# A change to a kernel

A Trainium2 kernel in raw Bass. Each change is traced through the code before it is run; then its result is given, and at the end why.

## The inputs

From the reference program:

~~~python
D_MODEL = 1024
BATCH = 1
SEQ = 512
DEPTH = 2
N_META = 16
ATT_HEAD_DIM = 64
ATT_HEADS = D_MODEL // ATT_HEAD_DIM
ATT_KV_HEADS = ATT_HEADS // 8
ATT_WIDTH = ATT_HEADS * ATT_HEAD_DIM
ATT_KV_WIDTH = ATT_KV_HEADS * ATT_HEAD_DIM
WINDOW = 128
ATT_BLOCK = 128
ROT_DIM = ATT_HEAD_DIM // 4
ROPE_THETA = 500000.0
M_HEADS = 4
M_V_DIM = D_MODEL // M_HEADS
M_QK_DIM = M_V_DIM // 2
M_WIDTH = M_HEADS * M_V_DIM
M_QK_WIDTH = M_HEADS * M_QK_DIM
CHUNK = 64
CONV_K = 4
MIX_WIDTH = ATT_WIDTH + M_WIDTH
SPLIT_SIZES = (ATT_WIDTH, ATT_KV_WIDTH, ATT_KV_WIDTH, ATT_WIDTH,
               M_QK_WIDTH, M_QK_WIDTH, M_WIDTH, M_HEADS, M_HEADS, M_WIDTH, M_WIDTH)
IN_WIDTH = sum(SPLIT_SIZES)
EPS = 1e-6
NEG = -1e30
N_MEM = 256
NEG_INF = -1e30
Q_BLOCK = 128
DIFF_HEADS = 8
DIFF_QK_DIM = 64
DIFF_V_DIM = 2 * DIFF_QK_DIM
DIFF_QK_WIDTH = 2 * DIFF_HEADS * DIFF_QK_DIM
DIFF_WIDTH = DIFF_HEADS * DIFF_V_DIM
DIL_GROUPS = ((128, 1), (512, 4), (2048, 16))
DIL_HEADS = 4
N_BRANCH = 3
def setup_inputs(seed=0):
    out = dict(first_inputs(seed))
    for name, value in second_inputs(seed + 1).items():
        if name != "x":
            out[name + "_2"] = value
    return out
def setup_inputs(seed=0):
    import zlib
    import numpy as np
    out = dict(_drawn_inputs(seed))
    spreads = {}
    factors = {'norm_g': 6.82,
     'attn_q_norm_g': 8.0,
     'attn_k_norm_g': 8.0,
     'attn_sink': 8.0,
     'mlstm_conv_b': 8.0,
     'mlstm_b_i': 177.5,
     'mlstm_out_norm_g': 8.0,
     'g_norm_2': 4.167,
     'diff_lambda_2': 3.033,
     'g_mem_2': 8.0,
     'g_final_2': 22.687}
    for name, (base, spread) in spreads.items():
        noise = np.random.default_rng([zlib.crc32(name.encode()), seed]).standard_normal(out[name].shape)
        drawn = base * np.exp(spread * noise) if base else spread * noise
        out[name] = __import__('jax').numpy.asarray(drawn.astype(out[name].dtype))
    for name, factor in factors.items():
        out[name] = (out[name] * factor).astype(out[name].dtype)
    return out
~~~

## The kernel

This version passes the check below. Parts that the changes do not touch are left out, as marked.

~~~python
from contextlib import ExitStack
import numpy as np
import concourse.bass as bass
from concourse import mybir
F32 = mybir.dt.float32
BF16 = mybir.dt.bfloat16
F32R = mybir.dt.float32r
ALU = mybir.AluOpType
ACT = mybir.ActivationFunctionType
X = mybir.AxisListType.X
L = 528
ZC = 25720
NM = 16
# ... lines 14 to 42 left out
class Ins:
# ... lines 44 to 46 left out
    def then_inc(self, name, *keys, by=1):
        self.eng.newest = (name, self.eng.sig.n.get(name, 0) + by)
        self.eng.sig.mark(name, (self.eng.newest, *keys), by)
        self.eng.open = False
        if self.real is not None:
            self.real.then_inc(self.eng.sig.sem[name], by)
        return self
class Eng:
    def __init__(self, e, name, sig):
        self.e, self.name, self.sig = e, name, sig
        self.seen, self.open, self.newest = {}, False, None
    def wait_ge(self, *keys):
        for k in keys:
            if self.e is None:
                self.sig.asked.add(k)
            elif self.sig.at[k] is not None:
                name, v = self.sig.at[k]
                if v > self.seen.get(name, 0):
                    self.e.wait_ge(self.sig.sem[name], v)
                    self.seen[name] = v
    def bar(self, name):
# ... lines 68 to 75 left out
    def tensor_tensor(self, o, a, b, op):
        return Ins(self, self.e and self.e.tensor_tensor(o, a, b, op))
# ... lines 78 to 96 left out
    def dma_start(self, o, i):
        return Ins(self, self.e and self.e.dma_start(o, i))
def bars(name):
    return [("bar", name, e) for e in ENGINES]
# ... lines 101 to 136 left out
def sched1():
    units = [[("mv", c, a) for a in range(5)] + [("cv", 2 * c, 0), ("cv", 2 * c + 1, 0)] for c in range(4)]
# ... lines 139 to 164 left out
def stream_plan():
# ... lines 166 to 186 left out
        for st in SCHED2:
# ... lines 188 to 219 left out
def fast_piece(r):
    blk, _, what, x, _ = stream_plan()[r]
    return blk == 2 and what == "in" and x >= 10240
# ... lines 223 to 233 left out
    at, owner, before = {}, [], {}
# ... lines 235 to 237 left out
        waits = []
# ... lines 239 to 256 left out
class Order:
    def __init__(self):
        self.o, self.plan = [], stream_plan()
        self.tasks, self.room, self.at = conversions(), 0, 0
        self.taken = self.converted = self.sq = self.g = self.gr = self.tg = self.sw = self.rot = 0
        self.owed = False
    def put(self, *step):
        self.o.append(step)
        if self.owed and step[0].endswith("ev"):
            self.owed = False
            self.weights()
# ... lines 268 to 275 left out
    def halves(self, n):
        self.room += n
        while self.at < len(self.tasks) and halves_of(self.tasks[self.at]) <= self.room:
            t = self.tasks[self.at]
            self.put(*t)
            self.room -= halves_of(t)
            self.at += 1
            self.converted += 1 if t[0] == "w" else 2 * (t[2] == 6)
# ... lines 284 to 298 left out
    def proj(self, key, nid, T, u, h, last=None):
# ... lines 300 to 306 left out
    def projr(self, key, nid, u, h, k0=0, k1=8):
# ... lines 308 to 367 left out
    def block1(self, l, sums):
        put, nid = self.put, l
        put("bar", ("b1", l))
        st = {"conv": None, "turn": []}
# ... lines 372 to 484 left out
        put("bar", ("att", l))
# ... lines 486 to 489 left out
        put("bar", ("pend", l))
        put("ss0", l)
        put("dex", l, 0)
        for h in range(5):
            if h < 4:
                put("mA", l, h)
            if h < 3:
                if h == 2:
                    put("decload", l, 3)
                put("dex", l, h + 1)
            if h >= 2:
                put("hsc", l, h - 2)
# ... lines 502 to 504 left out
            if h >= 1:
# ... lines 506 to 513 left out
                if h == 4:
                    put("hsc", l, 3)
# ... lines 516 to 530 left out
        add, flush = self.squares(1 + l)
        first = [(self.take(1, l, "out", n, 0), self.take(1, l, "out", n, 1)) for n in range(2)]
        for n in range(8):
            p = first[n] if n < 2 else (self.take(1, l, "out", n, 0), self.take(1, l, "out", n, 1))
# ... lines 535 to 538 left out
            if n == 0:
# ... lines 540 to 543 left out
                put("o1", l, 1, first[1], 0, 8)
# ... lines 545 to 551 left out
            if l == 1 and n == 1:
                put("memprep", 0)
# ... lines 554 to 558 left out
            flush()
            self.norm(2, kv)
        return lambda k: flush() if k == 7 else None
    def block2(self, l):
        put, nid = self.put, 2 + l
# ... lines 564 to 570 stand in the diff
                self.proj(("dqk", l, a), nid, 512, self.unit(2, l, 128 * a), 0, True)
                put("dqkev", l, a)
            elif kind == "v":
                if b == 0:
                    st["u"] = self.unit(2, l, 2048 + 256 * a)
                put("dvmm", l, a, b, st["u"])
# ... lines 577 to 579 left out
            else:
                if a % 2 == 0:
                    st["u"] = self.unit(2, l, 3072 + 128 * a)
                self.proj(("dg", l, a), nid, 512, st["u"], a % 2)
                put("dgev", l, a, self.nsq())
        for x in SCHED2[0]:
            work(*x)
# ... lines 587 to 592 stand in the diff
                work(*x)
            if 0 <= s - 2 < 32:
                put("dB", l, s - 2)
            if 0 <= s - 3 < 32:
                put("dC", l, s - 3, self.nsq())
        put("bar", ("dend", l))
        put("dnorm", l)
        for g in range(3):
            for x, col in enumerate((4096, 5632)):
                for c in range(2):
                    u = self.unit(2, l, col + 512 * g + 256 * c)
# ... lines 604 to 609 stand in the diff
                for h in range(8):
                    put("oT", l, h)
                put("yaspill", l)
                put("bar", ("gend", l))
                put("dtload", l)
# ... lines 615 to 622 left out
            else:
# ... lines 624 to 629 left out
                            self.weights()
                    if x < 2:
                        put("lvp", l, g, x + 2)
                for a in range(4):
# ... lines 634 to 644 stand in the diff
            for h in range(2):
                self.proj(("mq", l, 2 * c + h), nid, 512, u, h)
                put("mqev", l, 2 * c + h)
        def lg(c):
            u = self.unit(2, l, 8704 + 256 * c)
            for h in range(2):
                self.proj(("lg", l, 2 * c + h), nid, 512, u, h)
                put("lgev", l, 2 * c + h, self.nsq(), self.ngr())
        put("lse0", l)
        mq(0)
# ... lines 655 to 663 stand in the diff
            for i in range(4):
                put("pn", l, g, i)
        gr = self.gr
        for x in range(17):
# ... lines 668 to 677 left out
        put("bar", ("eend", l))
# ... lines 679 to 686 left out
        def mg(t):
            if t % 2 == 0:
                st["u"] = self.unit(2, l, 9728 + 128 * t)
            self.proj(("mg", l, t), nid, 512, st["u"], t % 2)
            put("mgev", l, t, self.nsq())
        def gates(bi, c, beside=lambda j: None):
            u = self.unit(2, l, 10240 + 1024 * bi + 256 * c)[0]
            tgs[bi, 2 * c], tgs[bi, 2 * c + 1] = tg = self.ntg(), self.ntg()
            n = self.nsq()
            for j in range(7):
                put("fp", l, bi, c, u, j)
                if j:
                    put("fe", l, bi, c, j - 1, n, *tg)
                    self.halves(1)
                beside(j)
            put("fe", l, bi, c, 6, n, *tg)
            self.halves(2)
        put("fA", l, 1)
        mg(0)
        put("fB", l, 0)
        mg(1)
        put("fC", l, 0)
        put("fA", l, 2)
        mg(2)
        put("fB", l, 1)
# ... lines 712 to 721 stand in the diff
            put("yasp", l, k)
        last = l == 1
        if last:
            put("gbload")
        for c in range(4):
            if c:
                gates(0, c)
# ... lines 729 to 736 left out
            gates(1, c)
# ... lines 738 to 740 left out
            gates(2, c)
# ... lines 742 to 751 left out
            for n in (2 * c, 2 * c + 1):
                p = self.take(2, l, "bm", n)
                for bi in (1, 2):
                    put("br", l, n, bi, p)
                    put("brev", l, n, bi, tgs[bi, n])
# ... lines 757 to 762 stand in the diff
            add, flush = self.squares(3)
        first = []
        for n in range(2):
            first.append(self.take(2, l, "out", n))
            put("o2", l, n, first[n], 0, 6)
        for n in range(8):
            p = first[n] if n < 2 else self.take(2, l, "out", n)
# ... lines 770 to 774 left out
            if not last and n == 1:
                put("memprep", l + 1)
# ... lines 777 to 793 left out
        put("final")
def order():
    m = Order()
    m.put("load")
    m.put("lines")
    m.put("consts")
    add, flush = m.squares(0)
# ... lines 801 to 807 left out
    def first(k):
        add(k)
        if k == 7:
            flush()
    sums = m.block1(0, first)
# ... lines 813 to 817 left out
def program(nc, I, out):
    with ExitStack() as ctx:
# ... lines 820 to 825 left out
        with nc.sbuf_tensor("xT", [128, 8 * L], F32) as XT:
            pass
        xT, xTr = k8(XT[:, :]), k8(sb("xTr", 8 * L, F32R)[:, :])
# ... lines 829 to 832 left out
        with nc.sbuf_tensor("aux", [128, 512], F32) as AUX:
# ... lines 834 to 837 left out
        with nc.sbuf_tensor("cst", [128, S_W + 2 * L], F32) as CR:
# ... lines 839 to 850 left out
        stg = [sb(f"st{i}", 1024)[:, :] for i in range(2)]
        cvh = [sb(f"ch{i}", 1024, F32R)[:, :] for i in range(NCV)]
        cvl = [sb(f"cl{i}", 1024, F32R)[:, :] for i in range(NCV)]
        PS = [ctx.enter_context(nc.psum_tensor(f"ps{i}", [128, 2, 512], F32)) for i in range(4)]
        dline = nc.dram_tensor("bias_lines", (20, LINE), F32, kind="Internal").ap()
        x_dram = nc.dram_tensor("x_spill", (2, 128, 4096), F32, kind="Internal").ap()
# ... lines 857 to 859 left out
        halves = [half_piece(r) for r in range(len(stream_plan()))]
        ring_at, ring_before = weight_ring()
        stage_at, stage_prev = stage_ring()
# ... lines 863 to 876 left out
        def first(l, t):
            return NM if l and t < 8 else 0
# ... lines 879 to 908 left out
        def quarters(u):
            p = [staged(u + h).rearrange("p (k n) -> p k n", k=4) for h in range(2)]
            return p[0][:, :, 0:128], p[0][:, :, 128:256], p[1][:, :, 0:128], p[1][:, :, 128:256]
        S1T = CR[:, 2304:2816].rearrange("p (k n) -> p k n", k=4)
        S2T = AUX[:, :].rearrange("p (k n) -> p k n", k=4)
        def source(u, j):
            a11, a21, a12, a22 = quarters(u)
# ... lines 916 to 923 left out
        xs = z(0, 4096).rearrange("p (a d) -> p a d", a=4)
# ... lines 925 to 1036 left out
        def tensor_program(pe):
# ... lines 1038 to 1063 left out
            def sqp(sid, k, n):
# ... lines 1065 to 1068 left out
                pe.wait_ge(("sqa", sid, k) if sid == 0 or k else ("sqs", sid, 6), ("ones",))
# ... lines 1070 to 1072 left out
            def project(key, T, u, h, last, xof, k0=0, k1=8):
# ... lines 1074 to 1078 left out
                for k in range(k0, k1):
                    wh, wl = (x[:, k % 4, c] for x in piece4(u[k // 4]))
                    xh, xl, there = xof(k)
                    pe.wait_ge(("cl", u[k // 4]), there)
# ... lines 1083 to 1094 left out
            def proj_t(key, ring, nid, n, xof, u, last):
                acquire(key, ring)
                ps = ps1(key)
                for k in range(8):
                    wh, wl = (x[:, k % 4, :] for x in piece4(u[k // 4]))
                    pe.wait_ge(("cl", u[k // 4]), ("hl", nid, 7))
# ... lines 1101 to 1112 left out
            def lvpm(l, g, x, c, r):
                wh, wl = piece4(r)
                pe.wait_ge(("cl", r), ("hph", l, g, x), ("hpl", l, g, x))
# ... lines 1116 to 1140 left out
            def qsum(l, t, n):
# ... lines 1142 to 1253 left out
            def mB(l, h, j, n_):
                key, (o, n) = ("mB", l, h, j), TILES[j]
                acquire(key, "BT" if j % 2 else "BO")
                pe.wait_ge(("ps", l, h), ("mv", l, h), ("mvones", l))
# ... lines 1258 to 1262 left out
            def hn(l, k):
                key = ("hn", l, k)
                acquire(key, "P3" if k % 2 else "P2")
                pe.wait_ge(("hsc", l, k // 2))
# ... lines 1267 to 1271 left out
            def o1(l, n, p, k0, k1):
# ... lines 1273 to 1276 left out
                for k in range(k0, k1):
                    wh, wl = (x[:, k % 8, :] for x in piece8(p[k // 8]))
                    _, yh, yl = y_of(k)
                    pe.wait_ge(("cl", p[k // 8]), ("ys", l, k))
# ... lines 1281 to 1298 left out
            def kvk(l, c, p):
# ... lines 1300 to 1302 left out
                pe.wait_ge(("cl", p), ("meml", l))
# ... lines 1304 to 1307 left out
            def kvv(l, a, x, u):
                key, o = ("kvv", l, a, x), slice(128 * a, 128 * a + 128)
                acquire(key, "BA")
                for k in range(8):
                    wh, wl = (y[:, k % 4, :] for y in piece4(u[k // 4]))
                    pe.wait_ge(("cl", u[k // 4]), ("meml", l))
# ... lines 1314 to 1374 left out
            def eT(l, x, q):
                key, (h, g, is_) = ("eT", l, x), DIL_UNITS[x]
                acquire(key, "BT")
                for i, o, c, w, v in dil_blocks(DIL_UNITS[x]):
                    pe.wait_ge(("pn", l, g, i))
# ... lines 1380 to 1401 left out
            def fB(l, i):
# ... lines 1403 to 1418 left out
            def fp(l, bi, c, u, j):
# ... lines 1420 to 1434 left out
                pe.wait_ge(("cl", u, j))
# ... lines 1436 to 1441 left out
            def br(l, n, bi, p):
# ... lines 1443 to 1446 left out
                for k in range(nk):
                    pe.wait_ge(("cl", p), ("bsrc", l, bi, k))
                    m = mm3(ps1(key), vh[:, k0 + k, :], vl[:, k0 + k, :], sh[:, k, :], sl[:, k, :], k == 0, k == nk - 1)
                m.then_inc("pe_branch", ("full", key), *([("wfree", p)] if bi != 1 else []))
            def o2(l, n, p, k0, k1):
# ... lines 1452 to 1455 left out
                for k in range(k0, k1):
                    pe.wait_ge(("cl", p), ("mgs", l, k))
# ... lines 1458 to 1460 left out
            def turn(n):
                key = ("turn", n)
                acquire(key, "BT")
                pe.wait_ge(("o2e", 1, n))
# ... lines 1465 to 1467 left out
            do = dict(xt=xt, sqp=sqp, proj=proj, projr=projr, mvmm=mvmm, dvmm=dvmm, lvmm=lvmm, lvpm=lvpm, lines=lines, qsum=qsum,
# ... lines 1469 to 1480 left out
        def scalar_program(act):
            def w(r):
                act.wait_ge(("st", r), *ring_before[(r,)])
                act.activation(used(r, conv_of(r)[0]), used(r, staged(r)), ACT.Copy).then_inc("act_whi", ("ch", r))
            def cv(u, j):
                act.wait_ge(*ring_before[u, j])
                act.wait_ge(("st", u + (j > 0)) if j in (0, 2, 5) else ("S", u, j))
                act.activation(product(u, j)[0], source(u, j), ACT.Copy).then_inc("act_whi", ("ch", u, j))
            def tph(l, x):
# ... lines 1490 to 1508 left out
            def xt(k):
                if k % 2:
# ... lines 1511 to 1513 left out
                    act.activation(xT[:, k, 0:16], ps[:, 1, 0:16], ACT.Copy).then_inc(
                        "act_xt", ("free", ("xt", k)), ("xT", k))
            def raw(nid, k):
                act.wait_ge(*([("o1e", 0, k), ("psbfree", 0, 3)] if nid else [("xT", k)]))
                act.activation(RH[k], xT[:, k, :], ACT.Identity, scale=P(f"g1_{nid}", k)).then_inc(
                    "act_raw", ("rawh", nid, k))
            def sqa(sid, k, n):
# ... lines 1521 to 1523 left out
                act.wait_ge(("o1e", sid - 1, k) if sid < 3 else ("o2e", 0, k),
                            *(sqw(n) if k < 2 else [("sqs", sid, min(k, 6) - (k < 7))]))
                act.activation(sq[n % 2][:, 0:L - lo], xT[:, k, lo:L], ACT.Square).then_inc("act_sq", ("sqa", sid, k))
# ... lines 1527 to 1571 left out
            def ropeq(l, t, n):
                act.wait_ge(("qr", l, t), ("full", ("qsum", l, t)))
# ... lines 1574 to 1660 left out
            def dex(l, h):
                act.wait_ge(("decm", l, h), ("g_cc", l))
                for i, (a, n) in enumerate(TILES):
                    e = PSB[h % 3][0:n, roff[i] + a:roff[i] + L]
                    act.activation(e, e, ACT.Exp, bias=CC[0:n, i, h:h + 1]).then_inc("act_decay", ("dex", l, h, i))
# ... lines 1666 to 1686 left out
            def memprep(l):
# ... lines 1688 to 1700 left out
            def dqkev(l, t):
# ... lines 1702 to 1813 left out
            def yasp(l, k):
                act.wait_ge(("ya2", l), *(bars(("eend", l)) if k < 5 else [("full", ("fA", l, 3))]))
                act.activation(YAh[:, k, :], YA2[:, k, :], ACT.Copy).then_inc("act_split", ("yah", l, k))
            def fA(l, i):
                key = ("fA", l, i)
                pv = ps2(key).rearrange("p a (b k) -> p (a b) k", b=2)
                act.wait_ge(("fnm", l, i), *bars(("eend", l)))
# ... lines 1821 to 1827 left out
            def fB(l, i):
                key = ("fB", l, i)
                act.wait_ge(("full", key), *bars(("eend", l)))
# ... lines 1831 to 1862 left out
            do = dict(w=w, sqa=sqa, nrm0=nrm0, nrmh=nrmh, prep=prep, lines=lines, qkev=qkev, qkn=qkn, ropeq=ropeq, swap=swap, xt=xt, raw=raw,
                      vtr=vtr, cvev=cvev, conv=conv, mvev=mvev, agev=agev, m_s=m_s, sA=sA, sB=sB, sC=sC, gr=gr,
                      gra=gra, grt=grt, dex=dex, mB=mB, goev=goev, ggev=ggev, ys=ys, memprep=memprep,
                      memturn=memturn, kvvev=kvvev, dqkev=dqkev, dvev=dvev, dgev=dgev, dA=dA, dB=dB, dC=dC,
                      lqev=lqev, lvev=lvev, lvp=lvp, lS=lS, lse0=lse0, mqev=mqev, lse1=lse1, lgev=lgev, eT=eT,
                      eP=eP, yasp=yasp, fA=fA, fB=fB, mgev=mgev, cv=cv, tph=tph, fe=fe, ybs=ybs, yms=yms, mgs=mgs, turn=turn,
                      osq=osq, bar=act.bar)
            for kind, *a in steps:
                if kind in do:
                    do[kind](*a)
        def vector_program(dve):
            def w(r):
                dve.wait_ge(("ch", r))
# ... lines 1876 to 1895 stand in the diff
                dve.scalar_tensor_tensor(x, x, P(f"g2_{l}", k), rstd[:, 0:512], ALU.mult, ALU.mult).then_inc(
                    "dve_fast", ("tn", l, k))
            def tpc(l, c):
                t2, t3, t1, t4 = TX
                o, a, b = ((t1, t3, t1), (t3, t2, t3), (t2, t2, t1), (t4, t4, t2))[c]
                dve.wait_ge(dve.newest)
                dve.tensor_tensor(o, a, b, ALU.subtract).then_inc("dve_fast", ("tp", l, (2, 1, 0, 3)[c]))
            def tpl(l, x):
                dve.wait_ge(("th", l, x))
                dve.tensor_tensor(TL[x], TX[x], TH[x].bitcast(F32), ALU.subtract).then_inc("dve_fast", ("T", l, x))
            def fe(l, bi, c, e, n, ta, tb):
# ... lines 1907 to 1912 left out
                elif e == 3:
                    dve.wait_ge(("full", key, 3))
                    dve.tensor_tensor(U3, r6, p1, ALU.add).then_inc("dve_fast", ("u3", *key))
                elif e == 4:
                    dve.wait_ge(("full", key, 4), ("u3", *key), *tgw(l, tb))
                    dve.tensor_tensor(h[:, 256:512], r5, U3, ALU.add).then_inc("dve_fast", ("c22", *key))
                elif e == 5:
                    dve.wait_ge(("full", key, 5), *tgw(l, tb))
                    dve.tensor_tensor(h[:, 0:256], r6, p1, ALU.add).then_inc("dve_fast", ("free", key, 1), ("c21", *key))
                elif e == 6:
# ... lines 1923 to 1925 left out
            def load():
# ... lines 1927 to 1930 left out
            def xt(k):
# ... lines 1932 to 1935 left out
                dve.tensor_copy(xT[:, k, 16:L], ps[:, 0, :])
                dve.tensor_copy(xT[:, k, 0:16], ps[:, 1, 0:16]).then_inc("dve_xt", ("free", ("xt", k)), ("xT", k))
            def raw(nid, k):
                dve.wait_ge(("rawh", nid, k), *([("full", ("hn", 0, 7)), ("psbfree", 0, 3)] if nid else []))
                dve.scalar_tensor_tensor(RL[nid][k], xT[:, k, :], P(f"g1_{nid}", k), RH[k].bitcast(F32), ALU.mult,
                                         ALU.subtract).then_inc("dve_raw", ("rawl", nid, k))
# ... lines 1942 to 1957 left out
            def nrm(nid, k):
# ... lines 1959 to 1962 left out
                dve.scalar_tensor_tensor(hnf[:, k, 0:T], xT[:, k, L - T:L], g, rstd[:, 0:T], ALU.mult,
                                         ALU.mult).then_inc("dve_ns", ("ns", nid, k))
            def nrml(nid, k):
                if k % 2 == 0:
                    T = L if nid < 2 else 512
                    dve.wait_ge(("hh", nid, k))
                    dve.tensor_tensor(hl[:, k, 0:T], hnf[:, k, 0:T], hh[:, k, 0:T].bitcast(F32), ALU.subtract).then_inc(
                        "dve_hl", ("hl", nid, k))
            def prep():
# ... lines 1972 to 1984 left out
                dve.tensor_tensor(ifl[:, :], ifs, ifh[:, :].bitcast(F32), ALU.subtract).then_inc("dve_prep")
# ... lines 1986 to 1991 left out
                for l in range(2):
                    dve.scalar_tensor_tensor(P("lam", l), stat[:, 5 + 2 * l:6 + 2 * l], -LAM0[l],
                                             stat[:, 4 + 2 * l:5 + 2 * l], ALU.add, ALU.subtract).then_inc(
                        "dve_prep", *([("tk",)] if l else []))
            def qsum(l, t, n):
                key = ("qsum", l, t)
# ... lines 1998 to 2001 left out
            def rope(l, t, n):
# ... lines 2003 to 2008 left out
            def ropeq(l, t, n):
# ... lines 2010 to 2015 left out
                dve.tensor_tensor(QL[t % 3][:, c], q[:, c], QH[t % 3][:, c].bitcast(F32), ALU.subtract).then_inc(
# ... lines 2017 to 2037 left out
            def vtr(l, g):
                k0, kb = ("vtr0", l), ("vtr", l)
                dve.wait_ge(("v0", l))
                dve.tensor_tensor(VS[64:80, :], ps1(k0)[0:16, 0:128], VS[0:16, :].bitcast(F32), ALU.subtract).then_inc(
                    "dve_v", ("free", k0))
                dve.wait_ge(("vh", l))
                dve.tensor_tensor(VL, ps1(kb).rearrange("p (a d) -> p a d", a=4), VH.bitcast(F32),
                                  ALU.subtract).then_inc("dve_v", ("free", kb), ("v", l))
# ... lines 2046 to 2066 left out
            def m_s(l):
# ... lines 2068 to 2079 left out
                dve.tensor_tensor(P0h, P0h, grow(v2(m0), 16), ALU.subtract).then_inc("dve_meta", ("m_a", l))
                dve.tensor_tensor(v2(e0), sk0, v2(m0), ALU.subtract).then_inc("dve_meta", ("m_b", l))
# ... lines 2082 to 2101 left out
            def sA(l, i):
# ... lines 2103 to 2128 left out
                dve.tensor_tensor(XMr[p][:, :, 32:48], Pb[p][:, :, 0:16], XM[p][:, :, 0:16], ALU.subtract).then_inc(
                    "dve_smax", ("sp", l, i))
            def sB(l, i):
                key, c = ("sB", l, i), 256 if i % 4 == 0 else 512
                dve.wait_ge(("sph", l, i))
                dve.tensor_tensor(PTL[i % 2][:, 0:c], ps2(key)[:, 0, 0:c], PTH[i % 2][:, 0:c].bitcast(F32),
                                  ALU.subtract).then_inc("dve_pt", ("free", key), ("spt", l, i))
            def grf(l, x):
                if x == 0:
                    dve.wait_ge(("g_ln", l))
                    dve.scalar_tensor_tensor(lf, ra, 0.0, rb, ALU.min, ALU.subtract).then_inc("dve_gates")
# ... lines 2140 to 2143 left out
                elif x == 1:
                    dve.tensor_tensor_scan(ra, cst[0:4, S_RS:S_RS + L], lf, 0.0, ALU.mult, ALU.add).then_inc("dve_gates")
                    dve.wait_ge(dve.newest)
                    dve.tensor_tensor(rb, li, ra, ALU.subtract).then_inc("dve_gates", ("g_rb", l))
                elif x < 7:
# ... lines 2149 to 2152 left out
                    dve.tensor_tensor(Rall[i], Rall[i], mr[:, a:L], ALU.subtract).then_inc(
# ... lines 2154 to 2162 left out
            def mA(l, h):
                dve.wait_ge(*bars(("pend", l)))
                for x, (i, a, b) in enumerate(MPARTS):
                    key, n = ("mA", l, h, x), TILES[i][1]
                    e = PSB[h % 3][0:n, roff[i] + a:roff[i] + b]
                    dve.wait_ge(("full", key), ("dex", l, h, i))
# ... lines 2169 to 2184 left out
            def hsc(l, h):
# ... lines 2186 to 2190 left out
                m.then_inc("dve_hsc", ("hsc", l, h))
# ... lines 2192 to 2207 left out
            def ys(l, k):
# ... lines 2209 to 2211 left out
                dve.tensor_tensor(lo[:, o:L], y[:, o:L], hi[:, o:L].bitcast(F32), ALU.subtract).then_inc(
                    "dve_split", ("ys", l, k))
            def o1ev(l, n):
# ... lines 2215 to 2217 left out
                dve.tensor_tensor(x, x, tok(key, OUT_T[l]), ALU.add).then_inc("dve_o1", ("free", key), ("o1e", l, n))
            def sqs(sid, k, ns):
                w, (a, b) = L if sid < 2 else 512, (sq[n % 2] for n in ns)
                dve.wait_ge(("sqa", sid, k), ("sqa", sid, 0) if k == 1 else ("sqs", sid, k - 1))
                dve.tensor_tensor(a[:, 0:w], a[:, 0:w], b[:, 0:w], ALU.add).then_inc("dve_sums", ("sqs", sid, k))
            def memprep(l):
# ... lines 2224 to 2227 left out
            def memturn(l):
# ... lines 2229 to 2237 left out
                dve.tensor_tensor(zr(mem_base[l] + 2048, 2048), z(mem_base[l] + 2048, 2048),
                                  zr(mem_base[l], 2048).bitcast(F32), ALU.subtract).then_inc("dve_mem", ("meml", l))
# ... lines 2240 to 2244 left out
            def dqkev(l, t):
                key, j, m_ = ("dqk", l, t), t % 4, t // 4 % 2
                for e in range(2):
                    (r, other), h = own(e), 2 * j + e
                    free = [("free", key)] if e else []
                    if t < 8:
                        dve.wait_ge(("dqh", l, h, m_))
                        dve.scalar_tensor_tensor(rev(QQl[h % 3][m_][r, :]), blocks(tok(key, 512)[r, :]), 0.125,
                                                 rev(QQ[h % 3][m_][r, :].bitcast(F32)), ALU.mult, ALU.subtract).then_inc(
                            "dve_k", *free, ("dql", l, h, m_))
                    else:
                        kk = KK[h % 3][m_]
                        dve.wait_ge(("dkh", l, h, m_))
                        dve.tensor_tensor(kk[other, :], tok(key, 512)[r, :], kk[r, :].bitcast(F32), ALU.subtract).then_inc(
# ... lines 2259 to 2298 left out
            def dnorm(l):
# ... lines 2300 to 2346 left out
            def lse1(l):
# ... lines 2348 to 2357 left out
                dve.tensor_tensor(LS, LS, M1.unsqueeze(1).to_broadcast([4, 3, 512]), ALU.subtract).then_inc(
# ... lines 2359 to 2376 left out
            def pn(l, g, i):
                if g < 2:
# ... lines 2379 to 2381 left out
                    dve.tensor_tensor(ap, ap, grow(fd[:, x0:x0 + 4], wd), ALU.mult).then_inc("dve_pn", ("pn", l, g, i))
# ... lines 2383 to 2413 left out
            def yasp(l, k):
                dve.wait_ge(("yah", l, k))
                dve.tensor_tensor(YAr[:, k, :], YA2[:, k, :], YAh[:, k, :].bitcast(F32), ALU.subtract).then_inc(
                    "dve_split", ("bsrc", l, 0, k))
            def ybs(l, k):
                dve.wait_ge(("ybh", l, k))
                dve.tensor_tensor(YBr[:, k, :], YB[:, k, :], YBh[:, k, :].bitcast(F32), ALU.subtract).then_inc(
                    "dve_split", ("bsrc", l, 1, k))
            def yms(l, k):
                dve.wait_ge(("ymh", l, k))
                dve.tensor_tensor(YMr[:, k, :], YM[:, k, :], YMh[:, k, :].bitcast(F32), ALU.subtract).then_inc(
                    "dve_split", ("bsrc", l, 2, k))
            def mgs(l, n):
                dve.wait_ge(("mgh", l, n))
                dve.tensor_tensor(MGr[:, n, :], MG[:, n, :], MGh[:, n, :].bitcast(F32), ALU.subtract).then_inc(
# ... lines 2429 to 2438 left out
            def fB(l, i):
                key = ("fB", l, i)
                dve.wait_ge(("full", key), *bars(("eend", l)))
# ... lines 2442 to 2445 left out
            def fC(l, i):
                out_ = ("fC", l, i)
                dve.wait_ge(("full", out_), *bars(("eend", l)))
                dve.tensor_copy(YM[:, :, 128 * i:128 * i + 128], ps1(out_).rearrange("p (h t) -> p h t", h=4)).then_inc(
                    "dve_fB", ("free", out_), ("fym", l, i))
            def mgev(l, t, n):
                key = ("mg", l, t)
                dve.wait_ge(("mgt", l, t), *bars(("eend", l)))
# ... lines 2454 to 2459 left out
            def brev(l, n, bi, tg):
                key, s = ("br", l, n, bi), TG[tg % 4]
                dve.wait_ge(("full", key), ("gt", l, bi, n), *bars(("eend", l)))
# ... lines 2463 to 2465 left out
                    return
                dve.scalar_tensor_tensor(s, s, 1.0, tok(key, 512), ALU.add, ALU.mult).then_inc("dve_br", ("free", key))
                dve.wait_ge(dve.newest, ("mg", l, n, bi - 1))
                dve.tensor_tensor(MG[:, n, :], MG[:, n, :], s, ALU.add).then_inc(
# ... lines 2470 to 2476 stand in the diff
                if n % 2 == 0:
                    key = ("turn", n)
                    dve.wait_ge(("full", key), ("full", ("br", 1, 7, 0)))
                    dve.tensor_copy(OT2[:, :, 128 * n:128 * n + 128], ps1(key).rearrange("p (a t) -> p a t", a=4)).then_inc(
                        "dve_out", ("free", key), ("ot", n))
            def final():
# ... lines 2483 to 2488 left out
            do = dict(w=w, load=load, sqs=sqs, xt=xt, raw=raw, qkev=qkev, vev=vev, gr=gr, nrm=nrm, nrml=nrml, prep=prep, rope=rope, qsum=qsum, ropeq=ropeq, qkn=qkn, swap=swap, vtr=vtr, conv=conv, agev=agev,
                      m_s=m_s, m_t=m_t, m_o=m_o, sA=sA, sB=sB, grf=grf, grt=grt, ss0=ss0, mA=mA, mB=mB, hsc=hsc,
                      ggev=ggev, hn=hn, ys=ys, o1ev=o1ev, memprep=memprep, memturn=memturn, kvk=kvk, dqkev=dqkev,
                      dvev=dvev, dgev=dgev, dA=dA, dA2=dA2, dnorm=dnorm, oT=oT, lqev=lqev, lvev=lvev, lvp=lvp, lS=lS, lse0=lse0,
                      lse1=lse1, lse2=lse2, pn=pn, lgev=lgev, lgm=lgm, eT=eT, eP=eP, yasp=yasp, ybs=ybs, yms=yms,
                      mgs=mgs, fA=fA, fB=fB, fC=fC, mgev=mgev, cv=cv, tpn=tpn, tpc=tpc, tpl=tpl, fe=fe, ymm=ymm, brev=brev, o2ev=o2ev, turn=turn, final=final,
                      bar=dve.bar)
            for kind, *a in steps:
# ... lines 2497 to 2502 stand in the diff
                    pool.tensor_tensor(sq[n % 2], xT[:, k, :], xT[:, k, :], ALU.mult).then_inc("pool_sq", ("sqa", 0, k))
            def nrml(nid, k):
                if k % 2:
                    T = L if nid < 2 else 512
                    pool.wait_ge(("hh", nid, k))
                    pool.tensor_tensor(hl[:, k, 0:T], hnf[:, k, 0:T], hh[:, k, 0:T].bitcast(F32), ALU.subtract).then_inc(
                        "pool_hl", ("hl", nid, k))
            def load():
                pool.memset(rot_all[:, :], 0.0).then_inc("pool_ones", ("rot0",))
            def rope(l, t, n):
                pool.wait_ge(("rotl", n), ("qks", l, t) if t < 8 else ("qkn", l, t))
                c = slice(first(l, t), L)
                pool.tensor_tensor(QF[t % 3][:, c], QF[t % 3][:, c], COS[:, c], ALU.mult).then_inc("pool_rope", ("ropec", l, t))
            def qsum(l, t, n):
# ... lines 2517 to 2521 left out
            def vz(l):
# ... lines 2523 to 2525 left out
            def mvones(l):
                pool.wait_ge(*bars(("b1", l)), ("full", ("q", l, 1)))
                pool.memset(MV[:, :, :, 256:258], 1.0).then_inc("pool_ones", ("mvones", l))
            def pn(l, g, i):
                if g == 2:
                    x0, ap = 16 * g + 4 * i, PD[g][:, i, :, 0:128]
                    pool.wait_ge(("lfw", l))
                    pool.tensor_tensor(ap, ap, grow(fd[:, x0:x0 + 4], 128), ALU.mult).then_inc("pool_pn", ("pn", l, g, i))
# ... lines 2534 to 2537 left out
            def dqkev(l, t):
# ... lines 2539 to 2546 left out
            def dex(l, h):
# ... lines 2548 to 2552 left out
            def hsc(l, h):
                pool.wait_ge(("mss", l, h, 4))
                rsqrt(ssq[:, :, h], 256, ("hss", l, h))
            def memprep(l):
                pool.wait_ge(("ms0", l))
                rsqrt(sm, 1024, ("memr", l))
            def dnorm(l):
                pool.wait_ge(("dss", l, 31))
                rsqrt(ss, 128, ("dsr", l))
# ... lines 2562 to 2568 stand in the diff
        def sync_program(sp):
# ... lines 2570 to 2579 stand in the diff
                sp.dma_start(used(r, staged(r)), used(r, I["stream"][r])).then_inc(
                    f"d_st{stage_at[r]}", ("st", r), by=16)
            def pieces(done):
                while ahead[0] < NP and (stage_prev[ahead[0]] is None or stage_prev[ahead[0]] in done):
                    piece(ahead[0])
                    ahead[0] += 1
            done = set()
            def w(r):
                done.add(r)
                pieces(done)
            def cv(u, j):
                if j == 3:
# ... lines 2592 to 2607 stand in the diff
                sp.dma_start(cst[:, 0:128], I["c_main"][:, 0:128]).then_inc("d_x", by=16)
                sp.dma_start(meta, I["meta"]).then_inc("d_x", by=16)
                for a in range(4):
                    sp.dma_start(xs[:, a, :], I["x"][0, 128 * a:128 * a + 128, :]).then_inc("d_x", by=16)
                sp.dma_start(par[:, 0:n_given], I["params"]).then_inc("d_x", ("x",), by=16)
            def consts():
                pieces(done)
                sp.dma_start(ifs, I["w_if"]).then_inc("d_consts", by=16)
                sp.dma_start(cst[:, S_BD:S_W], I["c_main"][:, C_BD:C_J]).then_inc("d_consts", by=16)
                sp.dma_start(masks, I["c_main"][:, C_MA:C_W]).then_inc("d_consts", by=16)
                sp.dma_start(lambdas, I["lambdas"]).then_inc("d_consts", ("consts",), by=16)
            def linest():
                sp.wait_ge(("tk",), *[("lsb", c) for c in range(0, LINE, 512)])
                sp.dma_start(dline, lsb).then_inc("d_line", ("line",), by=16)
            def grf(l, x):
                if x == 7:
                    sp.wait_ge(("g_rall", l))
                    for i, (a, n) in enumerate(TILES):
                        sp.dma_start(decay[l][:, roff[i] + a:roff[i] + L], Rall[i]).then_inc(
                            "d_dec", *([("dec", l)] if i == 4 else []), by=16)
            def gr(l):
                sp.wait_ge(("gz", l))
                sp.dma_start(ra, gz[4:8, :]).then_inc("d_gf", ("gf", l), by=16)
            def rot(l, t, n):
                c = slice(first(l, t), L)
                q, r = QF[t % 3][:, c], ROT[n % 2][:, c]
                sp.wait_ge(("qks", l, t) if t < 8 else ("qkn", l, t), ("rot0",) if n < 2 else ("rotfree", n - 2))
                for b in (0, 64):
                    sp.dma_start(r[b:b + 8, :], q[b + 8:b + 16, :]).then_inc(f"d_rot{n % 2}", by=16)
                    sp.dma_start(r[b + 8:b + 16, :], q[b:b + 8, :]).then_inc(
                        f"d_rot{n % 2}", *([("rotl", n)] if b else []), by=16)
            def decload(l, h):
                sp.wait_ge(("dec", l), *(bars(("att", l)) if h < 3 else [("psbfree", l, 0)]))
                src = bass.AP(tensor=decay.tensor, offset=(4 * l + h) * 1808, ap=[[0, 128], [1, 1808]])
                sp.dma_start(PSB[h % 3], src).then_inc(f"d_decl{h % 3}", ("decl", l, h), by=16)
            def memload(l):
                sp.wait_ge(("full", ("br", 0, 7, 0)) if l else ("psbfree", 1, 3))
                sp.dma_start(mem_in[l], I["mem_2"][0].rearrange("(a p) d -> p a d", p=128)).then_inc(
                    "d_mem", ("mem", l), by=16)
            def bias(off, h, nh, wd):
                return bass.AP(tensor=dline.tensor, offset=h * LINE + off, ap=[[1, 128], [LINE, nh], [1, wd]])
            def gload(l, h):
# ... lines 2650 to 2653 left out
                sp.dma_start(GT[h % 3].rearrange("p (a j) -> p a j", a=1), bias(0, h, 1, 896)).then_inc(
                    f"d_gt{h % 3}", ("gload", l, h), by=16)
# ... lines 2656 to 2658 left out
            def yaspill(l):
                sp.wait_ge(("yar", l))
                for x in range(4):
                    sp.dma_start(ya_dram[l][:, 1024 * x:1024 * x + 1024], z(12288 + 1024 * x, 1024)).then_inc(
                        "d_ya", *([("yas", l)] if x == 3 else []), by=16)
            def dtload(l):
                sp.wait_ge(*bars(("gend", l)))
                l2 = DIFF_LINE + DIL_LINES[0]
                sp.dma_start(DT[:, :, 0:256], bias(DIFF_LINE + 1, 8, 4, 256)).then_inc("d_dt", by=16)
                sp.dma_start(DT[:, :, 256:384], bias(l2 + 1, 12, 4, 128)).then_inc("d_dt", by=16)
                sp.dma_start(DT[:, :, 384:512], bias(l2 + DIL_LINES[1] + 1, 16, 4, 128)).then_inc(
                    "d_dt", ("dt", l), by=16)
            def yaload(l):
                sp.wait_ge(("yas", l), *bars(("eend", l)))
                sp.dma_start(z(14336, 4096), ya_dram[l]).then_inc("d_ya", ("ya2", l), by=16)
            def gbload():
                sp.wait_ge(("full", ("fC", 1, 3)))
                sp.dma_start(gb, I["gf_row"]).then_inc("d_gb", ("gb",), by=16)
            def final():
                for a in range(4):
                    sp.wait_ge(("fo", a))
                    sp.dma_start(out[0, 128 * a:128 * a + 128, :], OT2[:, a, :]).then_inc("d_out", ("out", a), by=16)
                sp.wait_ge(("out", 3))
            do = dict(w=w, cv=cv, xsp=xsp, xld=xld, load=load, rot=rot, grf=grf, decload=decload, consts=consts, linest=linest, gr=gr, memload=memload, gload=gload,
                      dA=dA, yaspill=yaspill, dtload=dtload, yaload=yaload, gbload=gbload, final=final)
            for kind, *a in steps:
                if kind in do:
                    do[kind](*a)
        programs = (("tensor", tensor_program), ("vector", vector_program), ("scalar", scalar_program),
                    ("gpsimd", gpsimd_program), ("sync", sync_program))
        names = dict(tensor="pe", vector="dve", scalar="act", gpsimd="pool", sync="sp")
# ... lines 2690 to 2710 left out
def _stream(g):
    plan = stream_plan()
# ... lines 2713 to 2715 left out
        def put(k0, w, r0, c0):
            k, c = w.shape[0] // 128, v.shape[2]
            v[:, k0:k0 + k, :] = w[:, c0:c0 + c].reshape(k, 128, c).transpose(1, 0, 2)
# ... lines 2719 to 2830 left out
~~~

## The check

Each version is built for the chip and then run in the instruction-level simulator with its race detector on. The run must end, and the outputs must be finite and agree with the reference within bounds. A version can fail by a data race, a semaphore race, a deadlock, NaN or inf, wrong values, a read of memory that it has not written, or a refusal by the build. The simulator fills memory that was never written with NaN and refuses most reads of bytes that still belong to an earlier tile.

## Change 1, to the kernel above

~~~diff
--- before.py
+++ after.py
@@ -564,7 +564,6 @@
         put("bar", ("b2", l))
         for h in range(3):
             put("gload", l, h)
-        put("xsp", l)
         st = {}
         def work(kind, a, b):
             if kind == "qk":
@@ -587,6 +586,8 @@
         for s in range(35):
             if s < 32:
                 put("dA", l, s)
+                if s % 4 == 2:
+                    put("xsp", l, s // 4)
             if 0 <= s - 1 < 32:
                 put("dA2", l, s - 1)
             for x in SCHED2[1 + s] if 1 + s < len(SCHED2) else []:
@@ -604,6 +605,14 @@
                     for h in range(2):
                         self.proj(("lq", l, g, x, 2 * c + h), nid, 512, u, h)
                         put("lqev", l, g, x, 2 * c + h)
+                        y = 4 * x + 2 * c + h
+                        if g == 1:
+                            put("tpn", l, y)
+                        elif g == 2 and y < 4:
+                            put("tpc", l, y)
+                        elif g == 2 and y < 6:
+                            put("tph", l, 5 - y)
+                            put("tpl", l, 5 - y)
                         if g and x and c + h == 1:
                             put("lvp", l, g, c)
             if g == 0:
@@ -634,11 +643,6 @@
                     put("lvev", l, g, 0, a, self.alt())
             for i in range(4):
                 put("lS", l, g, i)
-                if g < 2:
-                    put("tpn", l, 4 * g + i)
-                elif i:
-                    put("tpc", l, i - 1)
-        put("tpc", l, 3)
         put("bar", ("send", l))
         def mq(c):
             u = self.unit(2, l, 9216 + 256 * c)
@@ -655,9 +659,6 @@
         put("lse1", l)
         mq(1)
         put("lse2", l)
-        for x in range(2):
-            put("tph", l, x)
-            put("tpl", l, x)
         for g in range(3):
             if g == 1:
                 lg(0)
@@ -712,10 +713,14 @@
         mg(3)
         put("fC", l, 1)
         put("fA", l, 3)
-        for x in (2, 3):
-            put("tph", l, x)
-            put("tpl", l, x)
-        gates(0, 0, lambda j: put("fB", l, 2) if j == 3 else None)
+        def first(j):
+            if j == 3:
+                put("fB", l, 2)
+            elif j in (1, 2):
+                put("tph", l, j + 1)
+                put("tpl", l, j + 1)
+        self.halves(2)
+        gates(0, 0, first)
         put("fC", l, 2)
         put("fB", l, 3)
         for k in range(5, 8):
@@ -757,6 +762,7 @@
                 self.weights()
                 if c == 3:
                     put("xld", l, 2 * n - 10, 2 * n - 8)
+        self.room -= 2
         for n in (6, 7):
             put("mgs", l, n)
         if not last:
@@ -1876,20 +1882,9 @@
                 hi, lo = (used(r, x) for x in conv_of(r))
                 dve.tensor_tensor(lo, used(r, staged(r)), hi.bitcast(F32), ALU.subtract).then_inc("dve_wlo", ("cl", r))
             def cv(u, j):
-                a11, a21, a12, a22 = quarters(u)
-                if j == 0:
-                    dve.wait_ge(("st", u), ("st", u + 1), *bars(("eend", stream_plan()[u][1])))
-                    dve.tensor_tensor(S1T, a21, a22, ALU.add).then_inc("dve_wsum", ("S", u, 4))
-                    dve.wait_ge(dve.newest)
-                    dve.tensor_tensor(S2T, S1T, a11, ALU.subtract).then_inc("dve_wsum", ("S", u, 1))
-                elif j == 1:
-                    dve.tensor_tensor(a21, a11, a21, ALU.subtract).then_inc("dve_wsum", ("S", u, 3))
                 hi, lo = product(u, j)
                 dve.wait_ge(("ch", u, j), *([("S", u, j)] if j in (1, 3, 4, 6) else []))
                 dve.tensor_tensor(lo, source(u, j), hi.bitcast(F32), ALU.subtract).then_inc("dve_wlo", ("cl", u, j))
-                if j == 2:
-                    dve.wait_ge(("S", u, 1))
-                    dve.tensor_tensor(a12, a12, S2T, ALU.subtract).then_inc("dve_wsum", ("S", u, 6))
             def tpn(l, k):
                 x = xT[:, k, NM:L]
                 dve.wait_ge(("xs", l), ("rstd", 2 + l))
@@ -2470,7 +2465,7 @@
                     "dve_br", ("tgfree", tg), ("mg", l, n, bi))
             def o2ev(l, n):
                 key = ("o2", l, n)
-                dve.wait_ge(("full", key), ("xl", l, n))
+                dve.wait_ge(("full", key), ("xl", l, n // 2))
                 dve.scalar_tensor_tensor(xT[:, n, 16:L], tok(key, 512), 0.5, xT[:, n, 16:L], ALU.mult, ALU.add).then_inc(
                     "dve_o2", ("free", key), ("o2e", l, n))
             def turn(n):
@@ -2497,6 +2492,20 @@
                 if kind in do:
                     do[kind](*a)
         def gpsimd_program(pool):
+            units = [r for r in range(len(stream_plan())) if fast_piece(r) and stream_plan()[r][4] == 0]
+            older = dict(zip(units, [None] + units))
+            def cv(u, j):
+                a11, a21, a12, a22 = quarters(u)
+                if j == 0:
+                    pool.wait_ge(("st", u), ("st", u + 1), *bars(("eend", stream_plan()[u][1])))
+                    pool.tensor_tensor(a21, a11, a21, ALU.subtract).then_inc("pool_wsum", ("S", u, 3))
+                    pool.wait_ge(pool.newest, *([("cl", older[u], 1)] if older[u] is not None else []))
+                    pool.tensor_tensor(S2T, a22, a21, ALU.subtract).then_inc("pool_wsum", ("S", u, 1))
+                    pool.wait_ge(pool.newest, *([("cl", older[u], 4)] if older[u] is not None else []))
+                    pool.tensor_tensor(S1T, S2T, a11, ALU.add).then_inc("pool_wsum", ("S", u, 4))
+                elif j == 2:
+                    pool.wait_ge(("cl", u, 2))
+                    pool.tensor_tensor(a12, a12, S2T, ALU.subtract).then_inc("pool_wsum", ("S", u, 6))
             def sqa(sid, k, n):
                 if sid == 0:
                     pool.wait_ge(("xT", k), *sqw(n))
@@ -2562,7 +2571,7 @@
             def final():
                 pool.wait_ge(("so",))
                 rsqrt(so[:, 8:12], 1024, ("so2",))
-            do = dict(sqa=sqa, dqkev=dqkev, dex=dex, hsc=hsc, memprep=memprep, dnorm=dnorm, final=final, nrml=nrml, load=load, rope=rope, qsum=qsum, vz=vz, mvones=mvones, pn=pn, bar=pool.bar)
+            do = dict(sqa=sqa, dqkev=dqkev, dex=dex, hsc=hsc, memprep=memprep, dnorm=dnorm, final=final, nrml=nrml, load=load, rope=rope, qsum=qsum, vz=vz, mvones=mvones, pn=pn, cv=cv, bar=pool.bar)
             for kind, *a in steps:
                 if kind in do:
                     do[kind](*a)
@@ -2570,10 +2579,15 @@
             NP = len(stream_plan())
             free_of, ahead = {}, [0]
             for r in range(NP):
-                free_of[r] = ("cl", r) if not fast_piece(r) else ("cl", r, 3) if stream_plan()[r][4] == 0 else ("cl", r - 1, 6)
+                if not fast_piece(r):
+                    free_of[r] = [("cl", r)]
+                elif stream_plan()[r][4] == 0:
+                    free_of[r] = [("S", r, 4), ("cl", r, 3)]
+                else:
+                    free_of[r] = [("cl", r - 1, 6)]
             def piece(r):
                 if stage_prev[r] is not None:
-                    sp.wait_ge(free_of[stage_prev[r]])
+                    sp.wait_ge(*free_of[stage_prev[r]])
                 if stage_at[r] == 2:
                     l = stream_plan()[r][1]
                     sp.wait_ge(("ybr", l, 3), *bars(("eend", l)))
@@ -2592,16 +2606,15 @@
                     w(u)
                 elif j == 6:
                     w(u + 1)
-            def xsp(l):
-                sp.wait_ge(*[("o2e", 0, n) if l else ("o1e", 1, n) for n in range(8)])
-                for k in range(8):
-                    sp.dma_start(x_dram[l][:, 512 * k:512 * k + 512], xT[:, k, NM:L]).then_inc(
-                        "d_xs", *([("xs", l)] if k == 7 else []), by=16)
+            def xsp(l, k):
+                sp.wait_ge(("o2e", 0, k) if l else ("o1e", 1, k))
+                sp.dma_start(x_dram[l][:, 512 * k:512 * k + 512], xT[:, k, NM:L]).then_inc(
+                    "d_xs", *([("xs", l)] if k == 7 else []), by=16)
             def xld(l, k0, k1):
                 sp.wait_ge(("xs", l), ("full", ("fs", l, 2, 3), 6))
                 for k in range(k0, k1):
                     sp.dma_start(xT[:, k, NM:L], x_dram[l][:, 512 * k:512 * k + 512]).then_inc(
-                        "d_xl", ("xl", l, k), by=16)
+                        f"d_xl{k // 2}", *([("xl", l, k // 2)] if k % 2 else []), by=16)
             def load():
                 sp.dma_start(onehot, I["c_onehot"]).then_inc("d_lin", by=16)
                 sp.dma_start(z(6144 + LINE, 20, 32), I["rel_bias_2"]).then_inc("d_lin", ("lin",), by=16)
~~~

### Trace

1. The hunks in order:
 - `xsp` was one step for 8 chunks. It is now eight steps at `s % 4 == 2`.
 - `tpn`, `tpc`, `tph(0..1)` and `tpl(0..1)` move into the `lq` loop. `tph` and `tpl` for 2 and 3 move into `gates(0, 0)`.
 - `halves(2)` is added before the gates and `room -= 2` after them.
 - The weight sums move from Vector to GpSimd, touching `S1T` in CR, `S2T` in AUX and the staging quarters, on semaphore `pool_wsum`.
 - `o2ev` waits on `("xl", l, n // 2)`.
 - `free_of` becomes lists. The `xld` semaphore becomes `d_xl0..3`.

2. `xsp` trips: s = 2, 6, ..., 30 give k = 0..7, eight steps. Each waits for its own `("o1e", 1, k)` or `("o2e", 0, k)`. `d_xs` gains 16 per trip, and the `xs` mark sits at k = 7, so layer 0 waits for 128 and layer 1 for 256. Could a partial count pass? Both values equal the sum of every DMA issued so far on that semaphore, so 128 or 256 is reached only when all have landed. The Trainium skill's DMA page warns that a shared semaphore misleads at intermediate values; none is awaited here.

3. Who overwrites xT while it is spilled? `tpn` writes `xT[:, k, NM:L]` in place, after `wait_ge(("xs", l), ("rstd", 2 + l))`, and it is issued after the `dend` barrier step. Every `xsp` step is earlier in the order, so no wait cycle forms through the sync queue.

4. `tpn` index: at g = 1, y = 4x + 2c + h runs 0..7, once each. At g = 2, y = 0..3 gives `tpc` 0..3, y = 4 gives `tph`/`tpl` 1, and y = 5 gives 0. The old order also had all `tpn` before any `tpc`.

5. `tpc` waits only for `dve.newest`. Is that enough with `lqev` between? The operations are t1 = t3-t1, t3 = t2-t3, t2 = t2-t1, t4 = t4-t2. The newest marked Vector event is at or after the previous `tpc`, and the Vector queue is strict FIFO. Waiting for a later completion on that engine covers the earlier write. Each `tpc` still names its own key (2, 1, 0, 3).

6. `tph(1)` and `tph(0)` now run before the `send` barrier. Their bodies on the scalar side and the memory behind `TH`/`TL` are left out. Whether attention data still lives there cannot be decided. The printed `tpl` waits for `("th", l, x)`, which is put immediately before it.

7. `tph(2)` and `tph(3)` come after `fp` 1 and `fp` 2. Which `fp` reads which T is in omitted lines. The sums and differences match the Winograd form: S2 with T[0] at j = 1, S3 with T[1] at j = 3, S1 with T[2] at j = 4, a22 with T[3] at j = 5. Under that pairing, T[2] is put before `fp` 4 and T[3] before `fp` 5, so the PE finds its operand without a cycle.

8. Arithmetic of the sums. Old: S1 = a21+a22, S2 = S1-a11, a21' = a11-a21. New: a21' = a11-a21, S2 = a22-a21' = a22-a11+a21, S1 = S2+a11 = a21+a22. These are identical up to fp32 rounding. `a12 - S2T` is unchanged.

9. Reads and writes of the sums.
 - S3 is written after `("st", u)` and `("st", u + 1)`; product 0 takes only `st u`, consistent with a11, which GpSimd only reads.
 - S2T waits for `pool.newest` and `("cl", older, 1)`. Vector's `cl` follows Scalar's `ch`, so both readers of the old S2T are done.
 - GpSimd's own old reader, S6 of the older unit, is on `pool_wsum` below the awaited S3 count.
 - S1T waits for `("cl", older, 4)` and the S2T completion.
 - S6 waits for `("cl", u, 2)`, after both readers of the unmodified a12. S2T's completion was already awaited before S1T.
 
 The skill warns that consecutive Pool instructions are no barrier between cores; the `pool.newest` waits cover the direct chain.

10. First unit: `older` is None. Layer 0's first `cv` and layer 1's first wait for `eend` on all barred engines. Could a post-`eend` Vector user of AUX or CR[2304:2816] have relied on Vector order? The aliases at lines 834 to 850 are omitted, so no such user is printed. Later users after the gates: product 6 waits for S6 and product 4 for S4 on Vector, so Vector order covers the GpSimd writes.

11. Staging reuse. Piece u holds a11 and a21: `[("S", r, 4), ("cl", r, 3)]` covers GpSimd's last a11 read, the a21' read by S2T, and products 0 and 3. Piece u+1 is freed by `("cl", u, 6)`, which follows S6 and product 5. `sp.wait_ge(*...)` now unpacks lists, and all branches are lists.

12. Removed Vector waits: `st u`, `st u+1`, `bars(eend)`, `dve.newest` and `("S", u, 1)`. Vector product 0 reads a11 after `ch u,0`, which waited for `st u`. Products 2 and 5 reach `st u+1` through `ch`. Products 1, 3, 4 and 6 wait for their S key. Operands on GpSimd are SBUF F32 only, which is legal.

13. The lead of 2 halves. The first two extra conversions may wait on Scalar for slots that the PE frees. Could the PE in turn need Scalar? `fp` 0 and 1 use weights converted earlier, T[0] is put earlier, and PSUM owners before them have their evacuations put earlier. Whether `fp` j+1 needs a bank freed by `fe` j depends on lines 1420 to 1434, which are omitted. The printed `fe` shows a partial free only at e = 5, `("free", key, 1)`. `room -= 2` after the c loop returns the credit.

14. `xld`: each pair k, k+1 adds 32 to `d_xl{k // 2}`, marked at odd k. The printed steps at c = 3 load 2..3 and 4..5; the others are omitted. `o2ev` n waits for pair n // 2, the full sum. Layer 1 repeats at 64. The old single `d_xl` had intermediate waits with several DMAs in flight; the split removes them.

15. Weighing: no printed line shows a fault. The riskiest new access is GpSimd overwriting `S2T` while the previous unit's product 1 may be read, closed by `("cl", older[u], 1)`. Unresolved are the TH/TL memory before `send` and the two-half lead, which could give a race or a deadlock. The forecast is a pass.

Verdict before the run: it passes the check (chance of passing: 70 in 100).

### Result

The version passed the check. It also gave the right result on a Trainium2 chip.

## Why change 1 passed

A near version failed with a semaphore race:

~~~text
SemaphoreRace: DVE (I-24187) waits for semaphore $248 d_xl >= 16, which can be met by SP (I-32051) (incremented it to 16) and also by SP (I-32064) (incremented it to 128): on hardware the wait may pass after either.
~~~

From that version to this one:

~~~diff
--- before.py
+++ after.py
@@ -2466,5 +2466,5 @@
             def o2ev(l, n):
                 key = ("o2", l, n)
-                dve.wait_ge(("full", key), ("xl", l, n))
+                dve.wait_ge(("full", key), ("xl", l, n // 2))
                 dve.scalar_tensor_tensor(xT[:, n, 16:L], tok(key, 512), 0.5, xT[:, n, 16:L], ALU.mult, ALU.add).then_inc(
                     "dve_o2", ("free", key), ("o2e", l, n))
@@ -2615,5 +2615,5 @@
                 for k in range(k0, k1):
                     sp.dma_start(xT[:, k, NM:L], x_dram[l][:, 512 * k:512 * k + 512]).then_inc(
-                        "d_xl", ("xl", l, k), by=16)
+                        f"d_xl{k // 2}", *([("xl", l, k // 2)] if k % 2 else []), by=16)
             def load():
                 sp.dma_start(onehot, I["c_onehot"]).then_inc("d_lin", by=16)
~~~

The weakest place is the reload of `xT`. In the near version `xld` put every DMA on one `d_xl`, and `o2ev` waited for `("xl", l, n)`, so the first wait was for 16 while eight DMAs add up to 128. The message says this wait "can be met by SP (I-32051)" and also by SP (I-32064). The deciding rule, from the message and the Trainium skill's DMA page, is that DMAs in flight together finish in no fixed order, and an intermediate count does not say which bytes landed.

Here `f"d_xl{k // 2}"` gives each pair its own semaphore, marked only at odd `k`. `o2ev` waits for `("xl", l, n // 2)`: 32 in layer 0, 64 in layer 1, each the full sum issued so far. Layer 1 cannot fill a layer 0 wait, because its `xld` waits for `("xs", 1)`, behind `("o2e", 0, k)` for all eight `k`.

The kernel before the change had the same `d_xl` lines and passed. No printed line explains that; a wait is safe when each increment it did not count is ordered after the wait or after the increments it counted. `d_xs`, which the kernel before the change also had, is shared too, but only its totals, 128 and 256, are awaited.

The trace in hindsight. Step 14 decided it: it counts 32 and 64 on `d_xl{k // 2}` and names the old "intermediate waits with several DMAs in flight". Step 15 ranked the `S2T` overwrite first, though the near run failed at `d_xl`.

Steps 6, 7, 10 and 13 rested on left-out lines: the bodies of `tph`, which `fp` reads which `T`, the aliases of `AUX` and `CR`, and the banks and `weight_ring`. Step 7's pairing was a guess. The passing run and the right chip result show no fault from the early `TH`/`TL` writes or the two-half lead; they do not show which line protects them.

To carry over. When a reload is spread over several DMAs with per-chunk waits, check that each increment which an awaited value does not count is ordered after the wait or after the increments it counts; otherwise give each awaited group its own semaphore.
